# A change to a kernel

A Trainium2 kernel in raw Bass. Each change is traced through the code before it is run; then its result is given, and at the end why.

## The inputs

From the reference program:

~~~python
D_MODEL = 1024
BATCH = 1
SEQ = 512
DEPTH = 2
DEC_BATCH = 8
DEC_SEQ = 8
PAST_LEN = 2048
PAGE_SIZE = 128
HEAD_DIM = 64
A_HEADS = 8
A_KV_HEADS = 2
IDX_HEADS = 8
IDX_DIM = 64
TOPK_MAX = 256
B_HEADS = 8
C_HEADS = 8
C_KV_HEADS = 4
D_FF = 4 * D_MODEL
ROPE_THETA = 10000.0
NORM_EPS = 1e-6
SUBLN_EPS = 1e-5
Q_BLOCK = 128
A_Q_W = A_HEADS * HEAD_DIM
A_KV_W = A_KV_HEADS * HEAD_DIM
IDX_Q_W = IDX_HEADS * IDX_DIM
B_W = B_HEADS * HEAD_DIM
AB_SECTIONS = (A_Q_W, A_KV_W, A_KV_W, IDX_Q_W, IDX_DIM, IDX_HEADS, B_W, B_W, B_W)
AB_IN_W = A_Q_W + 2 * A_KV_W + IDX_Q_W + IDX_DIM + IDX_HEADS + 3 * B_W
AB_OUT_W = A_Q_W + B_W
C_Q_W = C_HEADS * 2 * HEAD_DIM
C_KV_W = C_KV_HEADS * 2 * HEAD_DIM
C_IN_W = C_Q_W + 2 * C_KV_W
kernel_name = 'hybrid_dsa_stickbreak_diffattn_step'
~~~

The reference program's inputs, by name, type and shape:

~~~text
x_prompt: float32 [1, 512, 1024]
x_sample: float32 [8, 8, 1024]
cache_a_k: float32 [1, 160, 128, 2, 64]
cache_a_v: float32 [1, 160, 128, 2, 64]
cache_a_kidx: float32 [1, 160, 128, 64]
cache_b_k: float32 [1, 160, 128, 8, 64]
cache_b_v: float32 [1, 160, 128, 8, 64]
cache_c_k: float32 [1, 160, 128, 4, 128]
cache_c_v: float32 [1, 160, 128, 4, 128]
page_table: int32 [8, 16]
norm_mix_pre: float32 [2, 1024]
norm_mix_post: float32 [2, 1024]
norm_ffn_pre: float32 [2, 1024]
norm_ffn_post: float32 [2, 1024]
w_in_ab: float32 [1, 1024, 2888]
w_out_ab: float32 [1, 1024, 1024]
w_in_c: float32 [1, 1024, 2048]
w_out_c: float32 [1, 1024, 1024]
c_lambda_q1: float32 [1, 64]
c_lambda_k1: float32 [1, 64]
c_lambda_q2: float32 [1, 64]
c_lambda_k2: float32 [1, 64]
c_subln: float32 [1, 128]
w_up: float32 [2, 1024, 4096]
w_down: float32 [2, 4096, 1024]
~~~

## The kernel

This version passes the check below. Parts that the changes do not touch are left out, as marked.

~~~python
import math
from contextlib import ExitStack
import concourse.bass as bass
import numpy as np
from concourse import mybir
F32 = mybir.dt.float32
I32 = mybir.dt.int32
ALU = mybir.AluOpType
ACT = mybir.ActivationFunctionType
AX = mybir.AxisListType
ds = bass.ds
P = 128
D = 1024
KD = D // P
SEQ = 512
NB, NQ = 8, 8
NS = NB * NQ
T = SEQ + NS
TH = T // 2
PAGES = 16
GP = 4
HD = 64
SCALE = HD ** -0.5
BIG = 1.0e30
EPS, SUB_EPS = 1e-6, 1e-5
LAMBDA_INIT = 0.8 - 0.6 * math.exp(-0.3 * 1)
KEYS = PAGES * P
KN = KEYS + NS
KPAD = KEYS + P
TOP_PROMPT, TOP_SAMPLE = 128, 256
HALF = KEYS // 2
IW = HALF + NS
OFF = [0, 128, 384, 768]
PW = 1280
N_AB, N_C, N_UP, N_OUT = 18, 12, 32, 8
RING = 4
G_AB = 0
G_OUT0 = G_AB + N_AB
G_UP0 = G_OUT0 + N_OUT
G_DN0 = G_UP0 + N_UP
G_C = G_DN0 + N_UP
G_OUT1 = G_C + N_C
G_UP1 = G_OUT1 + N_OUT
G_DN1 = G_UP1 + N_UP
G_ALL = G_DN1 + N_UP
O_AB = 0
O_OUT0 = O_AB + N_AB
O_UP0 = O_OUT0 + N_OUT
O_DN0 = O_UP0 + N_UP
O_C = O_DN0 + KD
O_OUT1 = O_C + N_C
O_UP1 = O_OUT1 + N_OUT
O_DN1 = O_UP1 + N_UP
CONST = [("ones", 128), ("ident", 128), ("rot", 128), ("zeros", 128), ("cos", T), ("sin", T),
         ("tri", 128), ("strict", 128), ("mask_i", NS), ("mask_b", NB // 2 * NS), ("mask_c", NB * NS),
         ("expand", 128), ("qmask", NS), ("sel_a", 64), ("sel_b", 64), ("sel_c", 64),
         ("kvmask", 2), ("bmask", 4),
         ("coef", 2), ("topk", 4), ("topk_neg", 4)]
COFF = {}
CW = 0
# ... lines 61 to 63 left out
def constants():
    c = np.zeros((P, CW), np.float32)
    def put(name, value):
        c[:value.shape[0], COFF[name]:COFF[name] + value.shape[1]] = value
# ... lines 68 to 77 left out
    pos = np.concatenate([np.arange(SEQ), np.tile(np.arange(KEYS, KEYS + NQ), NB)]).astype(np.float32)
# ... lines 79 to 104 left out
def trunk(nc, x_t, weights, w_v_ab, w_v_c, gains, subln, lambdas, const, pages, kidx, kv_ab, kv_c,
          y_t, ak_t, ik_t, bk_t, v_ab, ck_t, v_c):
    with ExitStack() as ctx:
        def sb(name, width, dt=F32):
            return ctx.enter_context(nc.sbuf_tensor(name, [P, width], dt))
        def sem(name):
            return ctx.enter_context(nc.semaphore(name))
        n_phys = kidx.shape[0]
        cst = sb("cst", CW)
        C = {n: cst[:, COFF[n]:COFF[n] + w] for n, w in CONST}
# ... lines 115 to 117 left out
        hs = sb("hs", KD * T)[:].rearrange("p (c t) -> p c t", c=KD)
        wr0 = sb("wring", RING * D)
        wring = wr0[:].rearrange("p (r k m) -> p r k m", r=RING, k=KD)
        ptab = ctx.enter_context(nc.sbuf_tensor("ptab", [1, NB * PAGES], I32))
        isel = sb("isel", 16, I32)
        arena = sb("arena", 33768)
# ... lines 124 to 127 left out
        def area(start, width):
            return arena[:, start:start + width]
        U = area(0, 32 * T).rearrange("p (c t) -> p c t", c=32)
        FB0 = 32 * T
        fb = area(FB0, KD * T).rearrange("p (c t) -> p c t", c=KD)
        RNG0 = 23528
        KVR = 4
        GW = GP * 640
        kv_ring = area(RNG0, KVR * GW).rearrange("p (s x) -> p s x", s=KVR)
        norm0 = sb("norm", 4 * T)
        sqs = norm0[:, 0:2 * T].rearrange("p (s t) -> p s t", s=2)
        rstd = norm0[:, 2 * T:3 * T]
        acc = norm0[:, 3 * T:4 * T]
        rope_t = sqs[:, 0]
        IK, IQ, AQ, AK, BQ, BK = 0, 1, 5, 9, 10, 14
        N_I = IQ + 4
        USES0 = 2 * NB
        VW = 648
# ... lines 146 to 152 left out
        wv = area(RNG0 + 2 * GW, KD * 640).rearrange("p (k w) -> p k w", k=KD)
        qc = area(0, 12 * T).rearrange("p (c t) -> p c t", c=12)
        vc0 = 12 * T
        vtc = area(vc0, 5 * 512).rearrange("p (t w) -> p t w", t=5)
        trc = vc0 + 5 * 512
        wvc = area(trc, KD * 512).rearrange("p (k w) -> p k w", k=KD)
        ps = [ctx.enter_context(nc.psum_tensor(f"ps{i}", [P, 1024], F32)) for i in range(4)]
        loads, loads0 = sem("loads"), sem("loads0")
        x_landed = [sem(f"x_landed{i}") for i in range(KD // 2)]
        acc_ready, stat_done, sqx_ready = sem("acc_ready"), sem("stat_done"), sem("sqx_ready")
        sq0_ready, sq0_used = sem("sq0_ready"), sem("sq0_used")
        wv_landed = sem("wv_landed")
        w_landed = [sem(f"w_landed{i}") for i in range(RING)]
        w_used = sem("w_used")
        dense_out = sem("dense_out")
        rot_done, rope_done = sem("rot_done"), sem("rope_done")
        rope_read = sem("rope_read")
        sq_ready, sq_used = sem("sq_ready"), sem("sq_used")
        rstd_ready = sem("rstd_ready")
        half_done, acc_half, stat_half, rstd_half = sem("half_done"), sem("acc_half"), sem("stat_half"), sem("rstd_half")
        relu_sq = sem("relu_sq")
        vtok_ready, vtok_out = sem("vtok_ready"), sem("vtok_out")
        ready0 = sem("ready0")
        ptab_landed = sem("ptab_landed")
        kidx_landed = [sem(f"kidx_landed{p}") for p in range(NB // 2)]
        kidx_landed_pool = [sem(f"kidx_landed_pool{p}") for p in range(2)]
        kv_landed = [sem(f"kv_landed{i}") for i in range(KVR)]
        kv_free = [sem(f"kv_free{i}") for i in range(KVR)]
        stored = sem("stored")
        h_ready, x_ready = sem("h_ready"), sem("x_ready")
# ... lines 183 to 189 left out
        PH = {"I": {n: sem(f"pI_{n}") for n in ("qk", "read", "soft")}}
# ... lines 191 to 193 left out
        SM = {}
# ... lines 195 to 202 left out
        UNITS_A, UNITS_AB, STEPS_AB = 16, 32, 38
        ROT_A = 8
# ... lines 205 to 211 left out
        UNITS_C, STEPS_C = 32, 36
# ... lines 213 to 218 left out
        def heads_turned(t):
            return [(0, 1)] if unit_ab(t)[4] <= 1 else [(0,), (1,)]
        def rounds_to(t):
            return sum(len(heads_turned(x)) for x in range(t))
        def uses_k0(p):
            return 4 * p - 2 if p else 0
        def uses_v0(p):
            return 4 * p + 4 if p < NB // 2 - 1 else USES0 - 2
# ... lines 227 to 229 left out
        def uses_k(b):
            return USES0 + (2 * b - 1 if b else 0)
        def uses_v(b):
            return USES0 + (2 * b + 2 if b < NB - 1 else 2 * NB - 1)
        UNITS_OF = {"C": [(r, i) for r in range(2) for i in range(4)]}
# ... lines 235 to 265 left out
        UNITS_I = [(2 * it + r, i) for it in range(2) for r in range(2) for i in range(1, 4)]
        AT_NEW = 11
        ORDER_I = "P0 P1 P2 S0 P3 P4 P5 S1 P6 P7 P8 S2 P9 P10 N S3 P11".split()
        SEL_W = [IW] + [(i + 1) * P for i in range(1, 4)]
        SEL_AT = [sum(SEL_W[:j]) for j in range(5)]
# ... lines 271 to 273 left out
        eq_p, cum_p, out_p = (area(512 * j, 512) for j in range(3))
        assert KPAD + 704 <= N_I * T
        cnt, sgn, kk, thr_b, keep_f, above, rest = (selw[:, 4 * j:4 * j + 4] for j in range(7))
        init_s = selw[:, 40:41]
        other = selw[:, 41:42]
        cand_i, thr_i, bit_i, keep_i = (isel[:, 4 * j:4 * j + 4] for j in range(4))
        SPLIT = [2, 1, 2, 1]
        SQ_BASE = [sum(KD + SPLIT[x] for x in range(c)) for c in range(4)]
        HALF_BASE = [sum(SPLIT[:c]) for c in range(4)]
        OPENED = [2 * c for c in range(4)]
        def thalf(ap, h):
            return ap[..., h * TH:(h + 1) * TH]
        block = ctx.enter_context(nc.Block())
        def load_index_keys(eng, p, s, h, landed_sem):
            for g in range(PAGES // 2):
                t = p * 2 * PAGES + s * PAGES + h * 8 + g
                page = eng.value_load(ptab[0:1, t:t + 1], min_val=0, max_val=n_phys - 1)
                eng.dma_start(kx[s][64 * h:64 * h + 64, p * 1024 + g * P:p * 1024 + (g + 1) * P],
                              kidx[ds(page, 1)].rearrange("o d t -> (o d) t")).then_inc(landed_sem, 16)
        def load_slot(eng, slot, source, width, v, at, n):
            pages_of = []
# ... lines 295 to 300 left out
            for pp, page in enumerate(pages_of):
                eng.dma_start(kv_ring[:, slot, pp * width:(pp + 1) * width],
                              source[v, ds(page, 1)].rearrange("o p x -> (o p) x")).then_inc(kv_landed[slot], 16)
        def load_pair(eng, mine, v, p, n):
            for g in range(4):
# ... lines 306 to 308 left out
        def load_layer0(eng, mine):
            load_pair(eng, mine, 0, 0, 0)
            with eng.Fori(1, NB // 2) as p:
                load_pair(eng, mine, 0, p, p * 4 - 2)
                load_pair(eng, mine, 1, p - 1, p * 4)
            load_pair(eng, mine, 1, NB // 2 - 1, USES0 - 2)
        def load_batch(eng, mine, v, b, n):
            for g in mine:
                load_slot(eng, g, kv_c, 512, v, b * PAGES + g * GP, n)
        def load_layer1(eng, mine):
            with eng.Fori(1, NB) as b:
                load_batch(eng, mine, 0, b, b * 2 + (USES0 - 1))
                load_batch(eng, mine, 1, b - 1, b * 2 + USES0)
            load_batch(eng, mine, 1, NB - 1, USES0 + 2 * NB - 1)
        @block.sync
        def _(sp):
            n0 = COFF["rot"]
            sp.dma_start(cst[:, 0:n0], const[:, 0:n0]).then_inc(loads0, 16)
            sp.dma_start(gain[:], gains).then_inc(loads0, 16)
            sp.dma_start(ptab[:], pages).then_inc(ptab_landed, 16)
            for k in range(0, KD, 2):
                sp.dma_start(xs[:, k:k + 2], x_t[:, k:k + 2]).then_inc(x_landed[k // 2], 16)
            sp.wait_ge(x_landed[2], 16)
            sp.dma_start(cst[:, n0:CW], const[:, n0:CW]).then_inc(loads, 16)
            sp.dma_start(small[:, 8:9], subln).then_inc(loads, 16)
            sp.dma_start(pen_p[:, 0:256], lambdas.rearrange("(o n) -> o n", o=1).broadcast_to([P, 256])).then_inc(loads, 16)
            sp.wait_ge(ptab_landed, 16)
            for p in range(NB // 2):
                for h in range(2):
                    load_index_keys(sp, p, 0, h, kidx_landed[p])
            sp.dma_start(wv, w_v_ab).then_inc(wv_landed, 16)
            load_layer0(sp, (0, 2))
            load_batch(sp, (0, 2), 0, 0, USES0)
            sp.wait_ge(w_used, G_C)
            sp.dma_start(wvc, w_v_c).then_inc(wv_landed, 16)
            load_layer1(sp, (0, 2))
            for h in range(2):
                for k in range(0, KD, 2):
                    sp.wait_ge(x_ready, 6 * KD + KD * h + k + 2)
                    sp.dma_start(thalf(y_t[:, k:k + 2], h), thalf(xs[:, k:k + 2], h)).then_inc(stored, 16)
            sp.wait_ge(stored, 112 + 128)
            sp.wait_ge(ik_stored, 16)
        @block.gpsimd
        def _(pool):
            def stream(g0, g1):
                def block(g, slot):
                    pool.wait_ge(w_used, g - (RING - 1))
                    src = weights[g] if isinstance(g, int) else weights[ds(g, 1)].rearrange("o p x -> (o p) x")
                    pool.dma_start(wring[:, slot], src.rearrange("p (k m) -> p k m", k=KD)).then_inc(w_landed[slot], 16)
                rounds = (g1 - g0) // RING
                with pool.Fori(0, rounds) as n:
                    for r in range(RING):
                        block(n * RING + (g0 + r), (g0 + r) % RING)
                for g in range(g0 + rounds * RING, g1):
                    block(g, g % RING)
            for r in range(RING):
                if r:
                    pool.wait_ge(x_landed[(2, 3, 3)[r - 1]], 16)
                pool.dma_start(wring[:, r], weights[r].rearrange("p (k m) -> p k m", k=KD)).then_inc(w_landed[r], 16)
            pool.wait_ge(ptab_landed, 16)
            for p, h in ((0, 0), (0, 1), (1, 0), (1, 1)):
# ... lines 370 to 375 left out
                pool.tensor_tensor(sqs[:, j % 2], sqs[:, j % 2], C["sin"], ALU.mult)
                pool.drain()
                pool.tensor_tensor(x, x, sqs[:, j % 2], ALU.add).then_inc(rope_done, 1)
                pool.drain()
            load_layer0(pool, (1, 3))
            pool.wait_ge(PH["AB"]["pv"], 2 * UNITS_AB)
            stream(G_OUT0, G_OUT0 + RING)
            load_batch(pool, (1, 3), 0, 0, USES0)
            stream(G_OUT0 + RING, G_OUT1 + RING)
            load_layer1(pool, (1, 3))
            stream(G_OUT1 + RING, G_ALL)
        def halves(t):
            return t[:].rearrange("p (h x) -> p h x", h=2)[:, :, 0:TH]
        def two(ap):
            return ap.rearrange("p (h x) -> p h x", h=2)
        @block.tensor
        def _(pe):
# ... lines 393 to 399 left out
            def norm_stats(ni, tokens=False):
                pe.wait_ge(acc_ready, ni)
                for t in range(5 if tokens else 0):
                    m = P if t < 4 else NS
                    pe.matmul(ps[3][0:m, 900 + t:901 + t], acc[:, t * P:t * P + m], C["ones"][:, 0:1], start=True, stop=True)
                for h in range(2):
                    mm = pe.matmul(ps[3][:, h * 512:h * 512 + TH], C["ones"], acc[:, h * TH:(h + 1) * TH], start=True, stop=True)
                mm.then_inc(stat_done, 1)
            def output(g, o, gstat, ostat, inp, sub, static, h0=None, u0=None):
                if not static or ostat >= 2:
                    pe.wait_ge(dense_out, o - 1)
# ... lines 411 to 423 left out
            def output_half(g, o, h, inp, sub=1, h0=None, inside=None):
                if h == 0:
                    pe.wait_ge(dense_out, o - 1)
                for b in range(sub):
                    slot = (g + b) % RING
                    if h == 0:
                        pe.wait_ge(w_landed[slot], landed(g, g, b))
                    for k in range(KD):
                        if h0 is not None:
                            pe.wait_ge(h_ready, h0 + KD * h + k + 1)
                        mm = pe.matmul(ps[o % 2][:, h * 512:h * 512 + TH], wring[:, slot, k], thalf(inp[:, b * KD + k], h),
                                       start=(b == 0 and k == 0), stop=(b == sub - 1 and k == KD - 1))
                        if h == 0 and b == sub - 1 and k == KD - 1:
                            mm.then_inc(half_done, 1)
                        if h == 1 and k == KD - 1:
                            mm.then_inc(w_used, 1)
                        if inside and b == 0 and k == 4:
                            inside()
            def half_stats(c, h):
                pe.wait_ge(acc_half, 2 * c + h + 1)
                pe.matmul(ps[3][:, h * 512:h * 512 + TH], C["ones"], thalf(acc, h), start=True, stop=True).then_inc(stat_half, 1)
            def closing(c, g0, o0, inp, sub=1, u0=None):
                first = KD - SPLIT[c]
                dense(g0, o0, first, inp, sub=sub, peel=2 if u0 is not None else 0, u0=u0)
                for j in range(first, KD):
                    output_half(g0 + j * sub, o0 + j, 0, inp, sub)
                for j in range(first, KD):
                    output_half(g0 + j * sub, o0 + j, 1, inp, sub, inside=(lambda: half_stats(c, 0)) if j == first else None)
            def opening(c, g0, o0):
                h0 = KD + 2 * KD * c
                output_half(g0, o0, 0, hs, h0=h0, inside=lambda: half_stats(c, 1))
                output_half(g0 + 1, o0 + 1, 0, hs)
                output_half(g0, o0, 1, hs, h0=h0)
                output_half(g0 + 1, o0 + 1, 1, hs)
            def landed(g, gstat, b):
                if isinstance(g, int):
                    return 16 * ((g + b) // RING + 1)
                return g[0] * (g[1] // RING * 16) + 16 * ((gstat + b) // RING + 1)
            def dense(g0, o0, n_out, inp, sub=1, peel=0, after=None, h0=None, u0=None):
                per = 4 if sub == 1 else 2
                rounds = (n_out - peel) // per
                left = n_out - peel - rounds * per
                def straight(j0, j1):
                    for j in range(j0, j1):
                        output(g0 + j * sub, o0 + j, g0 + j * sub, o0 + j, inp, sub, True,
                               h0 if j == 0 else None, u0 if j == 0 else None)
                        if after:
                            after(j, j, True)
                straight(0, peel)
                if rounds == 0:
                    straight(peel, n_out)
                    return
                with pe.Fori(0, rounds) as i:
                    for j in range(peel, peel + per):
                        output((i, per * sub), i * per + (o0 + j), g0 + j * sub, o0 + j, inp, sub, False)
                        if after:
                            after(i * per + j, j, False)
                straight(n_out - left, n_out)
            def rotate(o0, r0, src):
                def rot(j, jstat, static):
                    if static and jstat == 0:
                        return
                    pe.wait_ge(dense_out, j + o0)
                    if not static or r0 + jstat >= 2:
                        pe.wait_ge(rope_done, j + (r0 - 1))
                    for h in range(2):
                        mm = pe.matmul(ps[2][:, h * 512:h * 512 + TH], C["rot"],
                                       src[:, jstat - 1, h * TH:(h + 1) * TH] if static
                                       else src[:, ds(j - 1, 1), h * TH:(h + 1) * TH].rearrange("p o t -> p (o t)"),
                                       start=True, stop=True)
                    mm.then_inc(rot_done, 1)
                return rot
# ... lines 496 to 510 left out
            def i_prompt(k):
                chunk, i = UNITS_I[k]
                w = (i + 1) * P
                k += k >= AT_NEW
                if k >= 2:
                    pe.wait_ge(rope_done, N_I)
                    pe.wait_ge(PH["I"]["read"], k - 1)
                for s in range(2):
                    rows = slice(64 * s, 64 * s + 64)
                    pe.matmul(ps[k % 2][:, s * 512:s * 512 + w], qk[rows, IQ + chunk, i * P:(i + 1) * P],
                              qk[rows, IK, 0:w], start=True, stop=True).then_inc(PH["I"]["qk"], 1)
# ... lines 522 to 687 left out
            def turn_a(p, g):
                turn(p, g, s_a, sm["prob"], sm["turn_b"], p * 5 + g)
# ... lines 690 to 744 left out
                    q_sums(t - 2)
            pick(3)
            pe.wait_ge(SM["ab"]["done"], 4)
            def block_tail(layer, g_out, o_out, g_up, o_up, g_dn, o_dn):
                closing(2 * layer, g_out, o_out, hs)
                opening(2 * layer, g_up, o_up)
                def up_stats(j, jstat, static):
                    if static and jstat == 0:
                        norm_stats(2 * layer + 1)
                dense(g_up + 2, o_up + 2, N_UP - 2, hs, peel=2, after=up_stats)
                closing(2 * layer + 1, g_dn, o_dn, U, sub=4, u0=N_UP * layer)
            block_tail(0, G_OUT0, O_OUT0, G_UP0, O_UP0, G_DN0, O_DN0)
            rotate_c = rotate(O_C, 10, qc)
            def after_c(j, jstat, static):
                if j == 0:
                    norm_stats(2, tokens=True)
# ... lines 761 to 767 left out
            pe.wait_ge(vtok_out, 10)
            pe.wait_ge(dense_out, O_C + N_C)
            cph, sm = PH["C"], SM["c"]
            def p_scores(n):
# ... lines 772 to 886 left out
        def _(act):
            def rstd_of(ni, tokens=False):
                act.wait_ge(stat_done, ni)
                if tokens:
                    act.activation(small[:, 24:28], ps[3][:, 900:904], ACT.Ln, bias=eps, scale=1.0 / D)
                    act.activation(small[0:NS, 28:29], ps[3][0:NS, 904:905], ACT.Ln, bias=eps[0:NS], scale=1.0 / D)
                act.activation(two(rstd[:, 0:T]), halves(ps[3]), ACT.Ln, bias=eps, scale=1.0 / D)
                act.drain()
                if tokens:
                    act.activation(small[:, 24:28], small[:, 24:28], ACT.Exp, scale=-0.5)
                    act.activation(small[0:NS, 28:29], small[0:NS, 28:29], ACT.Exp, scale=-0.5)
                act.activation(rstd[:, 0:T], rstd[:, 0:T], ACT.Exp, scale=-0.5).then_inc(rstd_ready, 1)
# ... lines 899 to 914 left out
            def gained(c, h, k0, k1):
                for k in range(k0, k1):
                    act.wait_ge(x_ready, 2 * KD * c + KD * h + k + 1)
                    g = KD * (2 * c + 2) + k
                    act.activation(thalf(hs[:, k], h), thalf(xs[:, k], h), ACT.Copy, scale=gain[:, g:g + 1]).then_inc(h_ready, 1)
            def squared(h):
                for k in range(KD):
                    act.activation(thalf(fb[:, k], h), thalf(xs[:, k], h), ACT.Square).then_inc(sqx_ready, 1)
            def closing(c, g0, sub=1):
                first = KD - SPLIT[c]
                for j in range(first):
                    act.wait_ge(w_used, g0 + (j + 1) * sub)
                    if j >= 2:
                        act.wait_ge(sq_used, SQ_BASE[c] + j - 1)
                    act.activation(two(sqs[:, j % 2]), halves(ps[j % 2]), ACT.Square).then_inc(sq_ready, 1)
                    act.activation(two(fb[:, j]), halves(ps[j % 2]), ACT.Copy).then_inc(dense_out, 1)
                def part(j, h):
                    if h == 0:
                        act.wait_ge(half_done, HALF_BASE[c] + OPENED[c] + j - first + 1)
                        act.wait_ge(sq_used, SQ_BASE[c] + j - 1)
                    else:
                        act.wait_ge(w_used, g0 + (j + 1) * sub)
                    z = ps[j % 2][:, h * 512:h * 512 + TH]
                    act.activation(thalf(sqs[:, j % 2], h), z, ACT.Square).then_inc(sq_ready, 1)
                    op = act.activation(thalf(fb[:, j], h), z, ACT.Copy)
                    if h == 1:
                        op.then_inc(dense_out, 1)
                for j in range(first, KD):
                    part(j, 0)
                for j in range(first, KD - 1):
                    part(j, 1)
                factor(c, 0)
                early = 4 if SPLIT[c] == 2 else KD
                if c < 3:
                    gained(c, 0, 0, early)
                    if SPLIT[c] == 1:
                        squared(0)
                part(KD - 1, 1)
                if c < 3:
                    gained(c, 0, early, KD)
                factor(c, 1)
                if c < 3:
                    if SPLIT[c] == 2:
                        squared(0)
                    gained(c, 1, 0, KD)
                    squared(1)
            def outputs(g0, o0, n_out, dst, func, after, scaled=0):
                for j in range(n_out):
                    act.wait_ge(w_used, g0 + j + 1)
                    act.activation(two(dst[:, j]), halves(ps[(o0 + j) % 2]), func, scale=SCALE if j < scaled else 1.0).then_inc(dense_out, 1)
                    if j == 2:
                        after()
            def i_prompt(k):
                w = (UNITS_I[k][1] + 1) * P
                at = k + (k >= AT_NEW)
                act.wait_ge(PH["I"]["qk"], 2 * at + 2)
                if k == 0:
                    act.wait_ge(rope_done, N_I)
                if k >= 2:
                    act.wait_ge(PH["I"]["soft"], k - 1)
                z = s_i[:, k % 2].rearrange("p (s x) -> p s x", s=2)[:, :, 0:w]
                psv = ps[at % 2][:].rearrange("p (s x) -> p s x", s=2)[:, :, 0:w]
                act.activation(z, psv, ACT.Relu, scale=SCALE).then_inc(PH["I"]["read"], 1)
            def i_sample(p):
                act.wait_ge(i_qk, 8 * p + 8)
                for s in range(2):
                    act.activation(relu8[2 * p + s][:, 0:HALF], ps[2 + s][:], ACT.Relu, scale=SCALE).then_inc(i_relu, 1)
            def i_new():
                act.wait_ge(PH["I"]["qk"], 2 * AT_NEW + 2)
# ... lines 984 to 1155 left out
            def tail(layer, g_out, o_out, g_up, o_up, g_dn, o_dn):
                closing(2 * layer, g_out)
                if layer == 0:
                    act.wait_ge(stored, 64)
                    act.wait_ge(ik_stored, 16)
                else:
                    act.wait_ge(stored, 112)
                outputs(g_up, o_up, N_UP, U, ACT.Relu, lambda: rstd_of(2 * layer + 1))
                closing(2 * layer + 1, g_dn, sub=4)
            tail(0, G_OUT0, O_OUT0, G_UP0, O_UP0, G_DN0, O_DN0)
            outputs(G_C, O_C, N_C, qc, ACT.Copy, lambda: rstd_of(2, tokens=True), scaled=8)
            act.wait_ge(rope_done, 22)
            act.wait_ge(vtok_out, 10)
            act.dma_start(ck_t, qc[:, 8:12, :]).then_inc(stored, 16)
# ... lines 1170 to 1172 left out
            def p_exp(n):
                body, chunk, i, u, w = unit_c(n)
                act.wait_ge(cph["max"], n + 1)
                if n >= 2:
                    act.wait_ge(cph["turned"], n - 1)
# ... lines 1178 to 1181 left out
            def p_turn_out(n):
                body, chunk, i, u, w = unit_c(n)
                act.wait_ge(cph["turned"], n + 1)
                if n >= 2:
                    act.wait_ge(cph["pv"], n - 1)
                act.activation(tp_c[:, u, 0:w], ps[1][:, 0:w], ACT.Copy).then_inc(cph["turn_out"], 1)
            def c_keys_out(b, g):
                n = b * 5 + g
# ... lines 1190 to 1242 left out
        def _(dve):
# ... lines 1244 to 1260 left out
            def squares_on(c, j):
                dve.wait_ge(sq_ready, SQ_BASE[c] + SPLIT[c] + j + 1)
                dve.tensor_tensor(thalf(acc, 1), thalf(acc, 1), thalf(sqs[:, j % 2], 1), ALU.add).then_inc(sq_used, 1)
                dve.drain()
                if j == KD - 1:
                    dve.sem_inc(acc_half, 1)
            def post_norm(c, h, k0, k1):
                dve.wait_ge(rstd_half, 2 * c + h + 1)
                for k in range(k0, k1 + 1):
                    if k < k1:
                        g = KD * (2 * c + 1) + k
                        dve.scalar_tensor_tensor(thalf(fb[:, k], h), thalf(fb[:, k], h), gain[:, g:g + 1], thalf(rstd, h), ALU.mult, ALU.mult)
                    if k > k0:
                        x = thalf(xs[:, k - 1], h)
                        dve.tensor_tensor(x, x, thalf(fb[:, k - 1], h), ALU.add).then_inc(x_ready, 1)
                    dve.drain()
            def closing(c):
                squares(c)
                if SPLIT[c] == 2:
                    squares_on(c, KD - 2)
                    post_norm(c, 0, 0, 4)
                    squares_on(c, KD - 1)
                    post_norm(c, 0, 4, KD)
                else:
                    post_norm(c, 0, 0, KD)
                    squares_on(c, KD - 1)
                post_norm(c, 1, 0, KD)
                if c < 3:
                    dve.wait_ge(sqx_ready, 2 * KD * (c + 1))
                    dve.tensor_reduce(acc, fb.rearrange("p c t -> p t c"), AX.X, ALU.add).then_inc(acc_ready, 1)
            def rotate(n, n0, r0, dst):
                with dve.Fori(0, n) as j:
                    dve.wait_ge(rot_done, j + (r0 + 1))
                    x = dst[:, ds(j + n0, 1)].rearrange("p o t -> p (o t)")
                    dve.tensor_tensor(two(rope_t), halves(ps[2]), two(C["sin"]), ALU.mult)
                    dve.tensor_tensor(x, x, C["cos"], ALU.mult)
                    dve.drain()
                    dve.tensor_tensor(x, x, rope_t, ALU.add).then_inc(rope_done, 1)
                    dve.drain()
            def token_major(v0, dst, width):
                for t in range(5):
                    m = P if t < 4 else NS
                    dve.wait_ge(vtok_ready, v0 + t + 1)
                    dve.tensor_scalar(dst[0:m, t, 0:width], ps[2 + t % 2][0:m, 0:width], small[0:m, 24 + t:25 + t], None,
                                      ALU.mult).then_inc(vtok_out, 1)
            def square(layer, n0):
                dve.wait_ge(rstd_ready, 2 * layer + 2)
                with dve.Fori(0, N_UP) as j:
                    dve.wait_ge(dense_out, j + (n0 + 1))
                    u = U[:, ds(j, 1)].rearrange("p o t -> p (o t)")
                    dve.tensor_tensor(u, u, rstd[:, 0:T], ALU.mult)
                    dve.drain()
                    dve.tensor_tensor(u, u, u, ALU.mult).then_inc(relu_sq, 1)
            def i_prompt(k):
                chunk, i = UNITS_I[k]
                w = (i + 1) * P
                dve.wait_ge(PH["I"]["read"], k + 1 + (k >= AT_NEW))
                acc = pen_p[:, OFF[i]:OFF[i] + w]
                for s in range(2):
                    op = dve.scalar_tensor_tensor(acc, s_i[:, k % 2, s * 512:s * 512 + w], vt[:, i, 640 + 2 * chunk + s:641 + 2 * chunk + s],
                                                  acc, ALU.mult, ALU.add)
                    if s == 0:
                        dve.drain()
                op.then_inc(PH["I"]["soft"], 1)
                dve.drain()
# ... lines 1326 to 1553 left out
            def scan(lo, hi):
                rev = e_b[:, hi - 1:lo - 1 if lo else None:-1]
                dve.tensor_tensor_scan(rev, rev, rev, e_b[:, hi:hi + 1] if hi < KN else 0.0, ALU.add, ALU.bypass)
                dve.drain()
# ... lines 1558 to 1567 left out
            def weigh(p):
                dve.wait_ge(sm["pv"], p * 4 + 4)
                dve.scalar_tensor_tensor(om[:, 0:P].rearrange("p (n d) -> p n d", n=2), ps[3][:, 512:576].unsqueeze(1).broadcast_to([P, 2, 64]),
                                         small[:, 20 + p % 2:21 + p % 2], C["kvmask"].unsqueeze(2).broadcast_to([P, 2, 64]), ALU.mult, ALU.mult)
                for e in range(2):
                    dve.tensor_tensor(om[:, P * (e + 1):P * (e + 2)].rearrange("p (n d) -> p n d", n=2),
                                      ps[3][:, 576 + P * e:576 + P * (e + 1)].rearrange("p (n d) -> p n d", n=2),
                                      C["bmask"][:, 2 * e:2 * e + 2].unsqueeze(2).broadcast_to([P, 2, 64]), ALU.mult)
                dve.drain()
                dve.sem_inc(sm["weighed"], 1)
            def pair_out(p):
                dve.wait_ge(sm["picked"], p + 1)
                for e in range(2):
                    tok = p * 16 + SEQ + 8 * e
                    dve.tensor_copy(hs[:, 0:4, tok:tok + 8], ps[3][:, 512 + 32 * e:544 + 32 * e].rearrange("p (c q) -> p c q", c=4))
                tok = p * 16 + SEQ
                dve.tensor_copy(hs[:, 4:8, tok:tok + 16], ps[3][:, 576:640].rearrange("p (c q) -> p c q", c=4)).then_inc(sm["done"], 1)
                dve.drain()
# ... lines 1586 to 1618 left out
                    soft_plus(p, 1)
                    scan(1056, KN)
                if q == 6 and p < 4:
                    scan(0, 1056)
            weigh(3)
            pair_out(3)
            def tail(layer, o_up):
                closing(2 * layer)
                square(layer, o_up)
                closing(2 * layer + 1)
                dve.drain()
            tail(0, O_UP0)
            dve.wait_ge(rstd_ready, 3)
            for name in ("cos", "sin"):
                dve.tensor_tensor(C[name], C[name], rstd[:, 0:T], ALU.mult)
            dve.drain()
            rotate(12, 0, 10, qc)
            dve.memset(vtc[64:128, 4, :], 0.0)
# ... lines 1637 to 1643 left out
            def p_max(n):
# ... lines 1645 to 1649 left out
                dve.drain()
                dve.tensor_reduce(st_c[:, u, 0:2], both[:, :, 0:w], AX.X, ALU.max, negate=True).then_inc(cph["max"], 1)
            def p_mix(n):
                body, chunk, i, u, w = unit_c(n)
# ... lines 1654 to 1742 left out
            c_out(NB - 1)
            sub_scale(3)
            dve.wait_ge(sub_rstd, 5)
            z = hs[:, :, SEQ:T]
            dve.scalar_tensor_tensor(z, z, small[:, 9:10], sub_b[1][:, 0:512].rearrange("p (c t) -> p c t", c=KD),
                                     ALU.mult, ALU.mult).then_inc(sub_done, 1)
            tail(1, O_UP1)
def kernel(x_prompt, x_sample, cache_a_k, cache_a_v, cache_a_kidx, cache_b_k, cache_b_v, cache_c_k, cache_c_v,
           page_table, norm_mix_pre, norm_mix_post, norm_ffn_pre, norm_ffn_post, w_in_ab, w_out_ab, w_in_c, w_out_c,
           c_lambda_q1, c_lambda_k1, c_lambda_q2, c_lambda_k2, c_subln, w_up, w_down):
    import concourse.bacc as bacc
    from concourse.bass_utils import run_bass_kernel_spmd
    def flat(a, *shape):
        return np.asarray(a).reshape(shape)
    order = np.concatenate([np.concatenate([np.arange(64) + 64 * h, np.arange(64) + 64 * (h + 4)]) for h in range(4)])
    w_ab = flat(w_in_ab, D, -1)
    a_q, a_k, a_v, i_q, i_k, i_w, b_q, b_k, b_v = np.split(w_ab, np.cumsum([512, 128, 128, 512, 64, 8, 512, 512]), axis=1)
    cols_ab = np.concatenate([i_k, i_w, np.zeros((D, 56), np.float32), i_q, a_q[:, order], a_k, b_q, b_k], axis=1)
    w_c = flat(w_in_c, D, -1)
    out_ab = flat(w_out_ab, D, D)
    out_ab = np.concatenate([out_ab[:512][order], out_ab[512:]])
    up, down = np.asarray(w_up), np.asarray(w_down)
    def blocks(w):
        k, n = w.shape
        return w.reshape(k // D, KD, P, n // P, P).transpose(3, 0, 2, 1, 4).reshape(-1, P, D)
    weights = np.concatenate([blocks(w) for w in (cols_ab, out_ab, up[0], down[0], w_c[:, :1536], flat(w_out_c, D, D), up[1], down[1])])
    def by_row(w):
        return np.ascontiguousarray(w.reshape(KD, P, -1).transpose(1, 0, 2))
    x = np.concatenate([flat(x_prompt, SEQ, D), flat(x_sample, NS, D)])
    ak, av, ki = np.asarray(cache_a_k)[0], np.asarray(cache_a_v)[0], np.asarray(cache_a_kidx)[0]
    bk, bv, ck, cv = (np.asarray(c)[0] for c in (cache_b_k, cache_b_v, cache_c_k, cache_c_v))
    n = ak.shape[0]
    gains = np.stack([np.asarray(g)[layer] for layer in range(2) for g in (norm_mix_pre, norm_mix_post, norm_ffn_pre, norm_ffn_post)])
    keys_ab = np.concatenate([ak.reshape(n, P, 1, P), bk.reshape(n, P, 4, P)], axis=2).transpose(0, 3, 2, 1).reshape(n, P, 640)
    values_ab = np.concatenate([av.reshape(n, P, P), bv.reshape(n, P, 512)], axis=2)
    arrays = {
        "x_t": x.T.reshape(KD, P, T).transpose(1, 0, 2),
        "weights": weights,
        "w_v_ab": by_row(np.concatenate([a_v, b_v], axis=1)),
        "w_v_c": by_row(w_c[:, 1536:]),
        "gains": gains.reshape(8, KD, P).transpose(2, 0, 1).reshape(P, 64),
        "subln": flat(c_subln, P, 1),
        "lambdas": np.concatenate([flat(v, HD) for v in (c_lambda_q1, c_lambda_k1, c_lambda_q2, c_lambda_k2)]),
        "const": constants(),
        "pages": flat(page_table, 1, NB * PAGES),
        "kidx": ki.transpose(0, 2, 1),
        "kv_ab": np.stack([keys_ab, values_ab]),
        "kv_c": np.stack([ck.reshape(n, P, 4, P).transpose(0, 3, 2, 1).reshape(n, P, 512), cv.reshape(n, P, 512)]),
    }
    outs = {"y_t": (P, KD, T), "ak_t": (P, T), "ik_t": (64, T), "bk_t": (P, 4, T), "v_ab": (T, 640),
            "ck_t": (P, 4, T), "v_c": (T, 512)}
    nc = bacc.Bacc("TRN2", target_bir_lowering=False, num_devices=1)
    arrays = {f"in_{k}": np.ascontiguousarray(v) for k, v in arrays.items()}
    ins = [nc.dram_tensor(k, v.shape, mybir.dt.from_np(v.dtype), kind="ExternalInput").ap() for k, v in arrays.items()]
    res = [nc.dram_tensor(f"out_{k}", s, F32, kind="ExternalOutput").ap() for k, s in outs.items()]
    trunk(nc, *ins, *res)
    got = run_bass_kernel_spmd(nc, [arrays], core_ids=[0]).results[0]
    y, ak_n, ik_n, bk_n, v_n, ck_n, vc_n = (got[f"out_{k}"] for k in outs)
    def tokens(a):
        return a.transpose(2, 1, 0).reshape(T, -1)
    y = tokens(y)
    rows = [(ak_n.T, (2, HD)), (v_n[:, :P], (2, HD)), (ik_n.T, (HD,)), (tokens(bk_n), (8, HD)), (v_n[:, P:], (8, HD)),
            (tokens(ck_n), (4, 2 * HD)), (vc_n, (4, 2 * HD))]
    prompt = [np.ascontiguousarray(a[:SEQ]).reshape(1, 1, SEQ, *s) for a, s in rows]
    sample = [np.ascontiguousarray(a[SEQ:]).reshape(1, NB, NQ, *s) for a, s in rows]
    return (np.ascontiguousarray(y[:SEQ]).reshape(1, SEQ, D), np.ascontiguousarray(y[SEQ:]).reshape(NB, NQ, D),
            *prompt, *sample)
~~~

## The check

Each version is built for the chip and then run in the instruction-level simulator with its race detector on. The run must end, and the outputs must be finite and agree with the reference within bounds. A version can fail by a data race, a semaphore race, a deadlock, NaN or inf, wrong values, a read of memory that it has not written, or a refusal by the build. The simulator fills memory that was never written with NaN and refuses most reads of bytes that still belong to an earlier tile.

## Change 1, to the kernel above

~~~diff
--- before.py
+++ after.py
@@ -33,6 +33,8 @@
 OFF = [0, 128, 384, 768]
 PW = 1280
 N_AB, N_C, N_UP, N_OUT = 18, 12, 32, 8
+UP_PAIRS = (N_UP - 2) // 2
+P1, P2, P6, P4, P5, P3, P7 = range(7)
 RING = 4
 G_AB = 0
 G_OUT0 = G_AB + N_AB
@@ -46,11 +48,11 @@
 O_AB = 0
 O_OUT0 = O_AB + N_AB
 O_UP0 = O_OUT0 + N_OUT
-O_DN0 = O_UP0 + N_UP
+O_DN0 = O_UP0 + 2
 O_C = O_DN0 + KD
 O_OUT1 = O_C + N_C
 O_UP1 = O_OUT1 + N_OUT
-O_DN1 = O_UP1 + N_UP
+O_DN1 = O_UP1 + 2
 CONST = [("ones", 128), ("ident", 128), ("rot", 128), ("zeros", 128), ("cos", T), ("sin", T),
          ("tri", 128), ("strict", 128), ("mask_i", NS), ("mask_b", NB // 2 * NS), ("mask_c", NB * NS),
          ("expand", 128), ("qmask", NS), ("sel_a", 64), ("sel_b", 64), ("sel_c", 64),
@@ -134,6 +136,12 @@
         KVR = 4
         GW = GP * 640
         kv_ring = area(RNG0, KVR * GW).rearrange("p (s x) -> p s x", s=KVR)
+        TC0 = FB0 + KD * T
+        tc = area(TC0, 16 * TH).rearrange("p (n k t) -> p n k t", n=4, k=4)
+        SC0 = TC0 + 16 * TH
+        sc = area(SC0, 3072).rearrange("p (u n k m) -> p u n k m", u=2, n=3, k=4)
+        part_a, part_b = area(SC0 + 3072, TH), area(SC0 + 3072 + TH, TH)
+        part_c = area(SC0 + 3072 + 2 * TH, 2 * TH).rearrange("p (n t) -> p n t", n=2)
         norm0 = sb("norm", 4 * T)
         sqs = norm0[:, 0:2 * T].rearrange("p (s t) -> p s t", s=2)
         rstd = norm0[:, 2 * T:3 * T]
@@ -156,7 +164,9 @@
         vtc = area(vc0, 5 * 512).rearrange("p (t w) -> p t w", t=5)
         trc = vc0 + 5 * 512
         wvc = area(trc, KD * 512).rearrange("p (k w) -> p k w", k=KD)
-        ps = [ctx.enter_context(nc.psum_tensor(f"ps{i}", [P, 1024], F32)) for i in range(4)]
+        ps_all = ctx.enter_context(nc.psum_tensor("ps", [P, 4096], F32))
+        ps = [ps_all[:, i * 1024:(i + 1) * 1024] for i in range(4)]
+        banks = ps_all[:].rearrange("p (b x) -> p b x", b=8)[:, :, 0:TH]
         loads, loads0 = sem("loads"), sem("loads0")
         x_landed = [sem(f"x_landed{i}") for i in range(KD // 2)]
         acc_ready, stat_done, sqx_ready = sem("acc_ready"), sem("stat_done"), sem("sqx_ready")
@@ -171,6 +181,8 @@
         rstd_ready = sem("rstd_ready")
         half_done, acc_half, stat_half, rstd_half = sem("half_done"), sem("acc_half"), sem("stat_half"), sem("rstd_half")
         relu_sq = sem("relu_sq")
+        w_sums, h_sums = sem("w_sums"), sem("h_sums")
+        prod, kept_1, merged, scaled = sem("prod"), sem("kept_1"), sem("merged"), sem("scaled")
         vtok_ready, vtok_out = sem("vtok_ready"), sem("vtok_out")
         ready0 = sem("ready0")
         ptab_landed = sem("ptab_landed")
@@ -277,10 +289,13 @@
         init_s = selw[:, 40:41]
         other = selw[:, 41:42]
         cand_i, thr_i, bit_i, keep_i = (isel[:, 4 * j:4 * j + 4] for j in range(4))
+        SCALED_AT = [(), (), (0, 1)] + [(j - 1,) for j in range(3, UP_PAIRS)]
         SPLIT = [2, 1, 2, 1]
         SQ_BASE = [sum(KD + SPLIT[x] for x in range(c)) for c in range(4)]
         HALF_BASE = [sum(SPLIT[:c]) for c in range(4)]
         OPENED = [2 * c for c in range(4)]
+        def quad(ap, k, h):
+            return ap[:, 4 * k:4 * k + 4, h * TH:(h + 1) * TH]
         def thalf(ap, h):
             return ap[..., h * TH:(h + 1) * TH]
         block = ctx.enter_context(nc.Block())
@@ -338,6 +353,7 @@
                     load_index_keys(sp, p, 0, h, kidx_landed[p])
             sp.dma_start(wv, w_v_ab).then_inc(wv_landed, 16)
             load_layer0(sp, (0, 2))
+            sp.wait_ge(w_used, G_DN0)
             load_batch(sp, (0, 2), 0, 0, USES0)
             sp.wait_ge(w_used, G_C)
             sp.dma_start(wvc, w_v_c).then_inc(wv_landed, 16)
@@ -379,9 +395,9 @@
                 pool.drain()
             load_layer0(pool, (1, 3))
             pool.wait_ge(PH["AB"]["pv"], 2 * UNITS_AB)
-            stream(G_OUT0, G_OUT0 + RING)
+            stream(G_OUT0, G_DN0 + RING)
             load_batch(pool, (1, 3), 0, 0, USES0)
-            stream(G_OUT0 + RING, G_OUT1 + RING)
+            stream(G_DN0 + RING, G_OUT1 + RING)
             load_layer1(pool, (1, 3))
             stream(G_OUT1 + RING, G_ALL)
         def halves(t):
@@ -455,6 +471,47 @@
                 output_half(g0 + 1, o0 + 1, 0, hs)
                 output_half(g0, o0, 1, hs, h0=h0)
                 output_half(g0 + 1, o0 + 1, 1, hs)
+            def product(bank, w, x):
+                for k in range(4):
+                    mm = pe.matmul(bank, w[:, k], x[:, k], start=(k == 0), stop=(k == 3))
+                return mm
+            def pair(layer, n, g, o):
+                s0, s1 = g % RING, (g + 1) % RING
+                first = n % UP_PAIRS == 0
+                pe.wait_ge(w_landed[s0], 16 * (g // RING + 1))
+                if first:
+                    pe.wait_ge(dense_out, o + 1)
+                if n:
+                    pe.wait_ge(kept_1, n)
+                product(banks[:, P1], wring[:, s0, 0:4], quad(hs, 0, 0)).then_inc(prod, 1)
+                pe.wait_ge(w_sums, 4 * n + 1)
+                if first:
+                    pe.wait_ge(h_sums, 4 * layer + 1)
+                if n:
+                    pe.wait_ge(merged, 5 * n - 3)
+                product(banks[:, P5], sc[:, n % 2, 0], tc[:, 0]).then_inc(prod, 1)
+                pe.wait_ge(w_sums, 4 * n + 2)
+                if first:
+                    pe.wait_ge(dense_out, o + 2)
+                    pe.wait_ge(h_sums, 4 * layer + 3)
+                product(banks[:, P6], sc[:, n % 2, 1], tc[:, 1]).then_inc(prod, 1)
+                pe.wait_ge(w_sums, 4 * n + 3)
+                if n:
+                    pe.wait_ge(merged, 5 * n - 1)
+                if n % UP_PAIRS == 2:
+                    pe.wait_ge(rstd_ready, 2 * layer + 2)
+                product(banks[:, P7], wring[:, s1, 0:4], tc[:, 2]).then_inc(prod, 1)
+                product(banks[:, P2], wring[:, s0, 4:8], quad(hs, 1, 0)).then_inc(prod, 1)
+                pe.wait_ge(w_sums, 4 * n + 4)
+                product(banks[:, P3], sc[:, n % 2, 2], quad(hs, 1, 1)).then_inc(prod, 1)
+                if n:
+                    pe.wait_ge(merged, 5 * n)
+                if first:
+                    pe.wait_ge(h_sums, 4 * layer + 4)
+                for k in range(4):
+                    mm = pe.matmul(banks[:, P4], wring[:, s1, 4 + k], tc[:, 3, k], start=(k == 0), stop=(k == 3))
+                    if k in (0, 3):
+                        mm.then_inc(w_used, 1)
             def landed(g, gstat, b):
                 if isinstance(g, int):
                     return 16 * ((g + b) // RING + 1)
@@ -748,10 +805,12 @@
             def block_tail(layer, g_out, o_out, g_up, o_up, g_dn, o_dn):
                 closing(2 * layer, g_out, o_out, hs)
                 opening(2 * layer, g_up, o_up)
-                def up_stats(j, jstat, static):
-                    if static and jstat == 0:
+                for j in range(UP_PAIRS):
+                    pair(layer, layer * UP_PAIRS + j, g_up + 2 + 2 * j, o_up)
+                    if j == 1:
+                        pe.wait_ge(merged, 5 * (layer * UP_PAIRS + j) + 4)
                         norm_stats(2 * layer + 1)
-                dense(g_up + 2, o_up + 2, N_UP - 2, hs, peel=2, after=up_stats)
+                pe.wait_ge(merged, 5 * UP_PAIRS * (layer + 1))
                 closing(2 * layer + 1, g_dn, o_dn, U, sub=4, u0=N_UP * layer)
             block_tail(0, G_OUT0, O_OUT0, G_UP0, O_UP0, G_DN0, O_DN0)
             rotate_c = rotate(O_C, 10, qc)
@@ -958,6 +1017,26 @@
                         squared(0)
                     gained(c, 1, 0, KD)
                     squared(1)
+            def up_outputs(layer, g0, o0):
+                for j in range(2):
+                    act.wait_ge(w_used, g0 + j + 1)
+                    act.activation(two(U[:, j]), halves(ps[(o0 + j) % 2]), ACT.Copy).then_inc(dense_out, 1)
+                def squared_pair(m):
+                    act.wait_ge(scaled, layer * (UP_PAIRS + 1) + m + 1)
+                    act.activation(U[:, 2 * m:2 * m + 2], U[:, 2 * m:2 * m + 2], ACT.Square).then_inc(relu_sq, 2)
+                for j in range(UP_PAIRS):
+                    n = layer * UP_PAIRS + j
+                    act.wait_ge(prod, 6 * n + 1)
+                    if n:
+                        act.wait_ge(merged, 5 * n - 2)
+                    act.activation(part_a, banks[:, P1], ACT.Copy).then_inc(kept_1, 1)
+                    if j == 2:
+                        rstd_of(2 * layer + 1)
+                    for m in SCALED_AT[j]:
+                        if m >= 1:
+                            squared_pair(m - 1)
+                for m in range(UP_PAIRS - 2, UP_PAIRS + 1):
+                    squared_pair(m)
             def outputs(g0, o0, n_out, dst, func, after, scaled=0):
                 for j in range(n_out):
                     act.wait_ge(w_used, g0 + j + 1)
@@ -1160,7 +1239,7 @@
                     act.wait_ge(ik_stored, 16)
                 else:
                     act.wait_ge(stored, 112)
-                outputs(g_up, o_up, N_UP, U, ACT.Relu, lambda: rstd_of(2 * layer + 1))
+                up_outputs(layer, g_up, o_up)
                 closing(2 * layer + 1, g_dn, sub=4)
             tail(0, G_OUT0, O_OUT0, G_UP0, O_UP0, G_DN0, O_DN0)
             outputs(G_C, O_C, N_C, qc, ACT.Copy, lambda: rstd_of(2, tokens=True), scaled=8)
@@ -1285,9 +1364,13 @@
                     post_norm(c, 0, 0, KD)
                     squares_on(c, KD - 1)
                 post_norm(c, 1, 0, KD)
-                if c < 3:
-                    dve.wait_ge(sqx_ready, 2 * KD * (c + 1))
-                    dve.tensor_reduce(acc, fb.rearrange("p c t -> p t c"), AX.X, ALU.add).then_inc(acc_ready, 1)
+            def sum_squares(c):
+                dve.wait_ge(sqx_ready, 2 * KD * (c + 1))
+                dve.tensor_tensor(fb[:, 0:4], fb[:, 0:4], fb[:, 4:8], ALU.add)
+                dve.drain()
+                dve.tensor_tensor(fb[:, 0:2], fb[:, 0:2], fb[:, 2:4], ALU.add)
+                dve.drain()
+                dve.tensor_tensor(acc, fb[:, 0], fb[:, 1], ALU.add).then_inc(acc_ready, 1)
             def rotate(n, n0, r0, dst):
                 with dve.Fori(0, n) as j:
                     dve.wait_ge(rot_done, j + (r0 + 1))
@@ -1303,14 +1386,60 @@
                     dve.wait_ge(vtok_ready, v0 + t + 1)
                     dve.tensor_scalar(dst[0:m, t, 0:width], ps[2 + t % 2][0:m, 0:width], small[0:m, 24 + t:25 + t], None,
                                       ALU.mult).then_inc(vtok_out, 1)
-            def square(layer, n0):
-                dve.wait_ge(rstd_ready, 2 * layer + 2)
-                with dve.Fori(0, N_UP) as j:
-                    dve.wait_ge(dense_out, j + (n0 + 1))
-                    u = U[:, ds(j, 1)].rearrange("p o t -> p (o t)")
-                    dve.tensor_tensor(u, u, rstd[:, 0:T], ALU.mult)
+            def weight_sums(n, g):
+                s0, s1 = g % RING, (g + 1) % RING
+                a11, a12, a21, a22 = wring[:, s0, 0:4], wring[:, s0, 4:8], wring[:, s1, 0:4], wring[:, s1, 4:8]
+                s_1, s_2, s_4 = (sc[:, n % 2, i] for i in range(3))
+                dve.wait_ge(w_landed[s0], 16 * (g // RING + 1))
+                dve.wait_ge(w_landed[s1], 16 * ((g + 1) // RING + 1))
+                dve.tensor_tensor(s_1, a21, a22, ALU.add).then_inc(w_sums, 1)
+                dve.drain()
+                dve.tensor_tensor(s_2, s_1, a11, ALU.subtract).then_inc(w_sums, 1)
+                dve.tensor_tensor(a21, a11, a21, ALU.subtract).then_inc(w_sums, 1)
+                dve.drain()
+                dve.tensor_tensor(s_4, a12, s_2, ALU.subtract).then_inc(w_sums, 1)
+            def token_sums(layer):
+                h0 = KD + 4 * KD * layer
+                b11, b12, b21, b22 = quad(hs, 0, 0), quad(hs, 0, 1), quad(hs, 1, 0), quad(hs, 1, 1)
+                dve.wait_ge(h_ready, h0 + KD + 4)
+                dve.tensor_tensor(tc[:, 0], b12, b11, ALU.subtract).then_inc(h_sums, 1)
+                dve.wait_ge(h_ready, h0 + 2 * KD)
+                dve.tensor_tensor(tc[:, 2], b22, b12, ALU.subtract).then_inc(h_sums, 1)
+                dve.drain()
+                dve.tensor_tensor(tc[:, 1], tc[:, 2], b11, ALU.add).then_inc(h_sums, 1)
+                dve.drain()
+                dve.tensor_tensor(tc[:, 3], b21, tc[:, 1], ALU.subtract).then_inc(h_sums, 1)
+            def scale_pair(layer, o0, m):
+                if m == 0:
+                    dve.wait_ge(rstd_ready, 2 * layer + 2)
+                    dve.wait_ge(dense_out, o0 + 2)
+                u = U[:, 2 * m:2 * m + 2]
+                dve.scalar_tensor_tensor(u, u, 0.0, rstd[:, 0:T].unsqueeze(1).broadcast_to([P, 2, T]), ALU.max, ALU.mult).then_inc(scaled, 1)
+            def up_pairs(layer, g0, o0):
+                for j in range(UP_PAIRS):
+                    n = layer * UP_PAIRS + j
+                    out = U[:, 2 * j + 2:2 * j + 4]
+                    dve.wait_ge(kept_1, n + 1)
+                    dve.wait_ge(prod, 6 * n + 3)
+                    dve.tensor_tensor(part_b, part_a, banks[:, P6], ALU.add).then_inc(merged, 1)
                     dve.drain()
-                    dve.tensor_tensor(u, u, u, ALU.mult).then_inc(relu_sq, 1)
+                    dve.wait_ge(prod, 6 * n + 4)
+                    dve.tensor_tensor(part_c, part_b.unsqueeze(1).broadcast_to([P, 2, TH]), banks[:, P5:P7 + 1:2], ALU.add).then_inc(merged, 1)
+                    if j + 1 < UP_PAIRS:
+                        weight_sums(n + 1, g0 + 2 * j + 4)
+                    dve.wait_ge(prod, 6 * n + 5)
+                    dve.tensor_tensor(out[:, 0, 0:TH], part_a, banks[:, P2], ALU.add).then_inc(merged, 1)
+                    for m in SCALED_AT[j]:
+                        scale_pair(layer, o0, m)
+                    dve.wait_ge(prod, 6 * n + 6)
+                    dve.tensor_tensor(out[:, :, TH:T], part_c[:, 0:1].broadcast_to([P, 2, TH]), banks[:, P3:P7 + 1], ALU.add).then_inc(merged, 1)
+                    dve.wait_ge(w_used, g0 + 2 * j + 4)
+                    dve.tensor_tensor(out[:, 1, 0:TH], part_c[:, 1], banks[:, P4], ALU.add).then_inc(merged, 1)
+                    dve.drain()
+                    if j == 0:
+                        sum_squares(2 * layer)
+                for m in range(UP_PAIRS - 1, UP_PAIRS + 1):
+                    scale_pair(layer, o0, m)
             def i_prompt(k):
                 chunk, i = UNITS_I[k]
                 w = (i + 1) * P
@@ -1622,12 +1751,16 @@
                     scan(0, 1056)
             weigh(3)
             pair_out(3)
-            def tail(layer, o_up):
+            def tail(layer, g_up, o_up):
                 closing(2 * layer)
-                square(layer, o_up)
+                weight_sums(layer * UP_PAIRS, g_up + 2)
+                token_sums(layer)
+                up_pairs(layer, g_up, o_up)
                 closing(2 * layer + 1)
-                dve.drain()
-            tail(0, O_UP0)
+                if layer == 0:
+                    sum_squares(1)
+                dve.drain()
+            tail(0, G_UP0, O_UP0)
             dve.wait_ge(rstd_ready, 3)
             for name in ("cos", "sin"):
                 dve.tensor_tensor(C[name], C[name], rstd[:, 0:T], ALU.mult)
@@ -1746,7 +1879,7 @@
             z = hs[:, :, SEQ:T]
             dve.scalar_tensor_tensor(z, z, small[:, 9:10], sub_b[1][:, 0:512].rearrange("p (c t) -> p c t", c=KD),
                                      ALU.mult, ALU.mult).then_inc(sub_done, 1)
-            tail(1, O_UP1)
+            tail(1, G_UP1, O_UP1)
 def kernel(x_prompt, x_sample, cache_a_k, cache_a_v, cache_a_kidx, cache_b_k, cache_b_v, cache_c_k, cache_c_v,
            page_table, norm_mix_pre, norm_mix_post, norm_ffn_pre, norm_ffn_post, w_in_ab, w_out_ab, w_in_c, w_out_c,
            c_lambda_q1, c_lambda_k1, c_lambda_q2, c_lambda_k2, c_subln, w_up, w_down):
~~~

### Trace

1. The diff, in order:
- Constants: `UP_PAIRS` = 15 and P1, P2, P6, P4, P5, P3, P7 = banks 0 to 6. `O_DN0` and `O_DN1` become `O_UP + 2`.
- Arena views `tc`, `sc`, `part_a`, `part_b`, `part_c`, above `fb`.
- One PSUM tensor `ps_all`, with views `ps` and `banks`.
- Semaphores `w_sums`, `h_sums`, `prod`, `kept_1`, `merged`, `scaled`; the table `SCALED_AT`; the helper `quad`.
- SP: new wait `w_used, G_DN0` before the layer 1 prefetch. Pool: prefetch moved after `stream(G_OUT0, G_DN0 + RING)`.
- PE: `product` and `pair`; `block_tail` runs 15 pairs with `norm_stats` after pair 1.
- ACT: `up_outputs` copies P1 to `part_a` and squares U.
- DVE: `sum_squares`, `weight_sums`, `token_sums`, `scale_pair`, `up_pairs`; `square` removed.

2. Do the seven products give the right sums? With S1=A21+A22, S2=S1-A11, S3=A11-A21, S4=A12-S2, the code puts S1, S2, S4 in `sc` and S3 over a21. `tc` holds B12-B11, T2=B22-B12+B11, B22-B12 and B21-T2.
   - `part_b` = P1+P6. `part_c[0]` = that+P5, `part_c[1]` = that+P7.
   - Outputs are P1+P2, `part_c[0]`+(P3, P7), and `part_c[1]`+P4. Since `tc[3]` is the negated T4, the plus sign on P4 is right.
   - These are the four Winograd blocks. `banks[:, P5:P7+1:2]` selects banks 4 and 6; `banks[:, P3:P7+1]` selects 5 and 6. Each DVE operation has one PSUM input, as the Trainium skill's PSUM page demands.

3. Counts. `dense_out` gains 2 per up phase, matching `O_DN0 = O_UP0 + 2`, and the parity stays even. `prod` gains 6 per pair (P1, P5, P6, P7, P2, P3), `merged` 5, `w_sums` 4. `SCALED_AT` covers m=0..13 for j up to 14, and the closing loop adds 14 and 15, so `scaled` gains 16 per layer. ACT squares 0..12 in the loop and 13..15 after it, giving `relu_sq` 32. `h0` for layer 1 is 8+32=40, matching `opening` with c=2. All agree.

4. Are PSUM banks reused safely? At pair n, P1 waits `kept_1, n`. P5 waits `merged` 5n-3, the second merge of pair n-1, which reads banks 4 and 6. P7 waits 5n-1, the fourth, which reads 5 and 6. P4 waits 5n. P6, P2 and P3 follow those waits. At n=0, `dense_out` o+1 frees ps[0] and o+2 frees ps[1]; bank 6 was read for `rstd_half`, which DVE consumed before `w_sums` 1. At n=7 the values are 32, 34, 35; at n=14 they are 67, 69, 70. Each names the reader of the bank.

5. Statistics between pairs 1 and 2. PE waits `merged` 9 in layer 0, the fourth merge of pair 1, then writes banks 6 and 7. ACT's `rstd_of` comes at j=2 after `kept_1` 3, and P7 of pair 2 waits `rstd_ready` 2. `acc_ready` 1 comes from `sum_squares(0)` at the end of j=0, before PE needs it. No cycle: ACT needs only `prod` 13 and `merged` 8 first.

6. Could the weight ring deadlock? At j, DVE waits for blocks g0+2j+4 and g0+2j+5; their loads need `w_used` g0+2j+1 and g0+2j+2, met by pair j-1. PE's pair j uses sums made earlier. The in-place a21 write precedes P7 and the slot's release. `sc[(n+1)%2]` was last read at pair n-1, before `prod` 6n+4. `part_a` is rewritten after `merged` 5n-2, its third-merge reader. That closes.

7. Are the early writes to `tc`, `sc` and U ordered? `token_sums` waits h0+12 and h0+16, so all chunks read are ready. The first U write by DVE follows `kept_1`, which ACT gives after its `stored` and `ik_stored` waits, so the old store sources are done. Arena: TC0=23040, `tc` takes 4608 to 27648, `sc` to 30720, `part_a` to 31008, `part_b` to 31296, `part_c` to 31872, below 33768.

8. These views lie in `kv_ring`, which starts at 23528 with slots of 2560. Slot 3 starts at 31208. The layer 1 pages are 512 wide, so its four pages cover 31208 to 33256: that includes all of `part_c` (31296 to 31872). Slot 2's pages end at 30696, short of `part_a` at 30720.
   - Who holds off slot 3? Pool runs `stream(G_OUT0, G_DN0 + RING)`, whose last block waits `w_used, G_DN0`, then `load_batch(pool, (1, 3), 0, 0, USES0)`.
   - The last P4 increments `w_used` to G_UP0+32 = G_DN0. That covers PE's reads of `tc` and `sc`.

9. Does it cover DVE's reads of `part_c`? At j=14, DVE itself does `dve.wait_ge(w_used, g0 + 2 * j + 4)`, the same value G_DN0, and only then `dve.tensor_tensor(out[:, 1, 0:TH], part_c[:, 1], banks[:, P4], ALU.add)`. So the read of 31584 to 31872 starts after the very event that releases Pool. The fourth merge's read of `part_c[:, 0:1]` is also unordered, since PE's last P4 waits only for the previous pair's merges, `merged` 5n=70.
   - Could another wait order it? Between the wait for block G_DN0+3 and slot 3's DMAs stand slot 1's loads and the lines of `load_slot` that are left out. `kv_free` by its name counts ring releases of the AB phase; no printed line of the up phase touches it, and none of the printed Pool lines waits on `merged`.
   - In layer 0 `merged` 75 is waited for only by PE before the down projection. Pool's wait needs no increment from that projection, so this does not help.
   - The later start of the DMA is only timing. Pages 0 and 1 of slot 3 (31208 to 32232) write the bytes DVE reads.

10. Slots 0, 1 and 2 at that point: slots 0 and 1 hold `tc` and part of `sc`; slot 2 holds the rest of `sc`. They are last read by PE before `w_used` G_DN0 and last written by DVE earlier than PE's reads. Closed. Layer 1 has no later ring load.

11. Weighing: arithmetic, counts, banks and progress close. What remains is slot 3's prefetch against DVE's last read of `part_c` in layer 0, with no ordering on any printed line. Values would probably survive by timing, but the race detector should report it. A hidden wait in `load_slot` is the main doubt. The forecast is a data race.

Verdict before the run: it fails with a data race (chance of passing: 22 in 100).

### Result

The version failed with a data race.

~~~text
RaceCondition: Single-core race (core 0)
READ(arena) without proper synchronization with prior op WRITE(arena) which is DVE instruction #990, but this READ is only synchronized with DVE instructions through #989.
Prior Instruction I-15710 : DVE TensorTensor wait:S[prod]>=88 out=[dt.float32@arena_set+31296:[[33768, 128], [1, 576]]] in=[dt.float32@arena_set+31008:[[33768, 128], [0, 2], [1, 288]], dt.float32@ps_set+2048:[[4096, 128], [1024, 2], [1, 288]]] op=AluOpType.add  update:S[merged]++1
Current Instruction I-15715 : DVE TensorTensor wait:S[prod]>=90 out=[dt.float32@arena_set+17568:[[33768, 128], [576, 2], [1, 288]]] in=[dt.float32@arena_set+31296:[[33768, 128], [0, 2], [1, 288]], dt.float32@ps_set+2560:[[4096, 128], [512, 2], [1, 288]]] op=AluOpType.add  update:S[merged]++1
~~~

## Trying a fix

Prior I-15710 waits prod>=88 = 6*14+4: pair 14's second merge writes `part_c`, arena 31296 to 31872. Current I-15715 waits prod>=90: the fourth merge reads `part_c[:, 0:1]` on the same engine. Program order does not make that write visible. In pairs 0 to 13 the drains inside `weight_sums` lie between them; the change's `if j + 1 < UP_PAIRS:` skips them in the last pair, also in layer 1. A drain after the second merge repairs both. Steps 8 and 9 leave a second missing order: Pool's slot 3, from 31208, overwrites `part_c` and the end of `part_b` after only `w_used` G_DN0, likely nothing more. Pool needs `merged` 5 * UP_PAIRS = 75 before `load_batch`, since DVE's last merge follows `w_used`.

~~~diff
--- before.py
+++ after.py
@@ -397,4 +397,5 @@
             pool.wait_ge(PH["AB"]["pv"], 2 * UNITS_AB)
             stream(G_OUT0, G_DN0 + RING)
+            pool.wait_ge(merged, 5 * UP_PAIRS)
             load_batch(pool, (1, 3), 0, 0, USES0)
             stream(G_DN0 + RING, G_OUT1 + RING)
@@ -1426,4 +1427,5 @@
                     dve.wait_ge(prod, 6 * n + 4)
                     dve.tensor_tensor(part_c, part_b.unsqueeze(1).broadcast_to([P, 2, TH]), banks[:, P5:P7 + 1:2], ALU.add).then_inc(merged, 1)
+                    dve.drain()
                     if j + 1 < UP_PAIRS:
                         weight_sums(n + 1, g0 + 2 * j + 4)
~~~

The drain completes every `part_c` write before the fourth and fifth merges read it, in both layers. Pool then waits for all 75 merges of layer 0; the weights these need are already issued, so no cycle arises, and layer 1's increments follow the counted ones on DVE. No count or space changes. The remaining risk is a fault in left-out lines or in layer 1 that the early stop hid, such as another use of the arena. Chance of passing: 80 in 100.

The patched version passed the check.

The run confirms that the drain after the second merge removes the reported race; the patched version was not run on a chip. The drain supplies the missing order in the last pair; pairs 0 to 13 needed none. Pool's wait on `merged` was not tested alone: whether slot 3 needed it rests on the left-out `load_slot`. It gives up the overlap of Pool's prefetch with DVE's last merges of layer 0.

## Why change 1 failed

The rule comes from the message: a read needs an explicit order after an earlier write on its own engine. Before the change, `square` had its `dve.drain()` in every trip of the loop, under no guard.

On a chip this pair is likely harmless. The Trainium skill's VectorE page says the automatic pipeline flush does not make a same-engine read-after-write safe, but that one intervening DVE op removed the stale read in its measurements; two intervene here. Not run.

The trace in hindsight. The forecast of a data race was right, but not for the reported pair: steps 8 and 9 blamed the Pool load of ring slot 3. Step 11 is false in "What remains is slot 3's prefetch": the write and read of `part_c` within DVE at j = 14 also remained, and no step checked drains between DVE instructions. The slot 3 suspicion rested partly on the left-out `load_slot`. No run reported it, and the patched version added Pool's wait together with the drain, so its pass leaves that doubt unsettled.

To carry over. When the only drains between a write and a read on one engine sit inside a call under a loop guard, run the trip in which the guard is false and look for what then orders the pair.
